# Two-layer network: gated linear attention, S5 scan and gated feed-forward

A Trainium2 kernel in Tile, and a series of changes to it. Each change is traced through the code, then its result is given.

`Stream` loads weight chunks of `[128, 4, 512]` through `nc.sync` and splits each half, unless its chunk is in `self.raw`, into an F32R tile `hi` and a remainder `lo` on the scalar and vector engines. `linear` takes these units in plan order and accumulates three matmuls per contraction tile of a split unit (two activation halves against `hi`, one against `lo`) in PSUM tiles of tag `lin`, with one of tag `big` in a closing block; an `evac` function then reads the sums. Between units `pump` advances the generators in `self.urgent` by one step each and those in `self.bg` within a time budget, so mixer work and activation transposes are issued among the matmuls. The feed-forward layer runs in three parts: `evac_in` builds `a`, a generator in `self.urgent` transposes it into `ah` and `al`, and a second `linear` multiplies those by the output weights. Tile derives every wait for data from the order in which the code issues reads and writes, so a read must be issued after the write that it needs.

## The inputs

The reference program's inputs, by name, type and shape:

~~~text
x: float32 [1, 256, 2048]
norm_gains: float32 [2, 4, 2048]
w_in: float32 [1, 2048, 6160]
w_gate_up: float32 [1, 16, 512]
b_gate: float32 [1, 512]
gla_norm_gain: float32 [1, 1024]
w_out: float32 [1, 2048, 2048]
s5_lambda_re: float32 [1, 128, 64]
s5_lambda_im: float32 [1, 128, 64]
s5_log_step: float32 [1, 128]
s5_b_re: float32 [1, 128, 64, 16]
s5_b_im: float32 [1, 128, 64, 16]
s5_c_re: float32 [1, 128, 16, 64]
s5_c_im: float32 [1, 128, 16, 64]
s5_d: float32 [1, 2048]
w_glu: float32 [1, 2048, 4096]
w_ffn_in: float32 [2, 2048, 11264]
w_ffn_out: float32 [2, 5632, 2048]
~~~

## The kernel

This version passes the check below. Parts that the changes do not touch are left out, as marked.

~~~python
from contextlib import ExitStack
import numpy as np
import concourse.bass as bass
import concourse.tile as tile
from concourse import mybir
F32 = mybir.dt.float32
F32R = mybir.dt.float32r
I32 = mybir.dt.int32
AF = mybir.ActivationFunctionType
ALU = mybir.AluOpType
AX = mybir.AxisListType
PSUM = bass.MemoryType.PSUM
DRAM = bass.MemoryType.DRAM
D = 2048
KT = 16
DFF = 5632
EPS = 1e-6
EXPSET = "natural_log_exp_and_others"
def constants():
    i = np.arange(128)
    s, t = i[:, None], i[None, :]
    cols = [s == t, s >= t, s < t, np.ones((128, 128)), s < t]
    cols.append(s < 64)
    cols.append(s >= 64)
    cols.append(s % 16 == np.arange(16)[None, :])
    lev = [(s // (2 * b) == t // (2 * b)) & (s % (2 * b) < b) & (t % (2 * b) >= b) for b in (64, 32, 16, 8, 4, 2, 1)]
    return {"consts": np.concatenate([np.asarray(c, np.float32) for c in cols], axis=1),
            "masks": np.concatenate([np.asarray(c, np.float32) for c in lev], axis=1)}
C_ID, C_TRI, C_SB, C_ONE, C_PAR = 0, 128, 256, 384, 640
C_M16 = C_PAR + 2
C_W = C_M16 + 16
LOG2E = 1.4426950408889634
LN2 = (0.693145751953125, 1.4286068203094172e-06)
HALFPI = (1.5703125, 4.837512969970703125e-4, 7.549789954891882e-8)
MAGIC = 12582912.0
class Eng:
    def __init__(self, real, least, fixed, per):
        self.real, self.least, self.fixed, self.per, self.ns = real, least, fixed, per, 0.0
    def __getattr__(self, name):
        f = getattr(self.real, name)
        def call(*a, **k):
            out = a[0] if a else k.get("out")
            if hasattr(out, "shape") and name != "dma_start":
                self.ns += max(self.least, self.fixed + self.per * float(np.prod(out.shape[1:])))
            return f(*a, **k)
        return call
class Core:
    def __init__(self, nc):
        self.vector = Eng(nc.vector, 120.0, 70.0, 1.05)
        self.scalar = Eng(nc.scalar, 200.0, 200.0, 0.84)
        self.tensor, self.gpsimd, self.sync = nc.tensor, nc.gpsimd, nc.sync
class Stream:
    def __init__(self, nc, pool, raw_bufs, part_bufs):
        self.nc, self.pool = nc, pool
        self.raw_bufs, self.part_bufs = raw_bufs, part_bufs
        self.plan, self.loaded, self.split, self.used = [], [], [], 0
        self.limit, self.loans, self.lent = None, [], 0
        self.extra = []
        self.raw, self.free = set(), 0
    def add(self, w, k0, n0, kts):
        for c in range(0, kts, 4):
            self.plan.append((w, k0 + c * 128, n0))
    def buffer(self, name):
        return self.pool.tile([128, 4, 512], F32, tag="wraw", name=name, bufs=self.raw_bufs)
    def load(self):
        i = len(self.loaded)
        w, k, n = self.plan[i]
        t = self.buffer(f"wraw{i}")
        for c in ((0, 4),) if i else ((0, 2), (2, 4)):
            a, b = c
            self.nc.sync.dma_start(t[:, a:b], w[k + a * 128:k + b * 128, n:n + 512].rearrange("(c p) n -> p c n", p=128))
        self.loaded.append(t)
    def part(self, tag, name, dt=F32R):
        return self.pool.tile([128, 2, 512], dt, tag=tag, name=name, bufs=self.part_bufs)
    def convert(self, to=None):
        u = len(self.split)
        c, half = divmod(u, 2)
        while len(self.loaded) <= c:
            self.load()
        raw = self.loaded[c][:, 2 * half:2 * half + 2, :]
        if c in self.raw:
            self.split.append((raw, None))
            return
        hi, lo = to or (self.part("whi", f"whi{u}"), self.part("wlo", f"wlo{u}"))
        self.nc.scalar.copy(hi, raw)
        self.nc.vector.tensor_sub(lo, raw, hi.bitcast(F32))
        self.split.append((hi, lo))
        if half:
            self.reload()
    def fill(self, upto):
        upto = min(upto, 2 * len(self.plan))
        while len(self.split) < upto:
            self.convert()
    def fill_extra(self):
        if self.extra and len(self.split) // 2 < len(self.loaded):
            self.convert(self.extra.pop(0))
            return 1
        return 0
    def reload(self):
        end = len(self.plan) if self.limit is None else self.limit
        while True:
            while (self.used if self.free in self.raw else len(self.split)) >= 2 * self.free + 2:
                self.free += 1
            room = self.free + self.raw_bufs
            if len(self.loaded) < min(end, room):
                self.load()
            elif self.loans and len(self.loaded) == end and end + self.lent < room:
                self.loans.pop(0)()
                self.lent += 1
            else:
                break
    def next(self, ahead):
        self.fill(self.used + ahead)
        got, self.split[self.used] = self.split[self.used], None
        self.used += 1
        return got
class Kern:
    def __init__(self, tc, io):
        self.tc, self.nc, self.io = tc, Core(tc.nc), io
        self.bg, self.urgent, self.rest = [], [], []
        self.tail = None
    budget = 500.0
    ahead = 3
    def pump(self):
        v, a = self.nc.vector, self.nc.scalar
        v0, a0 = v.ns, a.ns
        self.step()
        for _ in range(len(self.bg)):
            g = self.bg.pop(0)
            more = True
            while more:
                if v.ns - v0 > self.budget or a.ns - a0 > self.budget:
                    self.bg.insert(0, g)
                    return
                try:
                    more = next(g)
                except StopIteration:
                    g = more = None
            if g is not None:
                self.bg.append(g)
    def step(self):
        self.urgent = [g for g in self.urgent if next(g, self) is not self]
    def products(self, ps, acts, tb, u, part):
        hi, lo = part
        mm = self.nc.tensor.matmul
        if lo is None:
            for kk in range(2):
                k = 2 * u + kk
                mm(ps, lhsT=self.whole[k][:, tb * 128:(tb + 1) * 128], rhs=hi[:, kk, :], start=(k == 0), stop=(k == len(acts) - 1))
            return
        x = [[a[:, tb * 128:(tb + 1) * 128] for a in acts[2 * u + kk]] for kk in range(2)]
        for kk in range(2):
            for part in range(2):
                mm(ps, lhsT=x[kk][part], rhs=hi[:, kk, :], start=(u + kk + part == 0), stop=False)
        for kk in range(2):
            mm(ps, lhsT=x[kk][0], rhs=lo[:, kk, :], start=False, stop=(2 * u + kk == len(acts) - 1))
    def linear(self, blocks, acts, evac, opening=None, mid=None, hooks=None, spare=None):
        nc, ws = self.nc, self.ws
        units = len(acts) // 2
        G = 4
        for bi, nb in enumerate(blocks):
            closing = mid is not None and bi == len(blocks) - 1
            pt = self.plin([128, 2, 512])
            ps = [pt[:, 0, :], self.pbig([128, 512]) if closing else pt[:, 1, :]]
            def mm(tb, uu, part):
                self.products(ps[tb], acts, tb, uu, part)
            given = 0
            if closing and spare:
                ws.extra += spare()
            u = opening(mm) if bi == 0 and opening else 0
            end = units - G if closing else units
            while u < end:
                if bi == 0 and hooks and u in hooks:
                    hooks[u]()
                ws.reload()
                p = ws.next(self.ahead)
                mm(0, u, p)
                mm(1, u, p)
                if bi == 0 and hooks and u + 0.5 in hooks:
                    hooks[u + 0.5]()
                u += 1
                if closing and ws.extra:
                    ws.fill(ws.used + 4 + given)
                    given += ws.fill_extra()
                if u < units:
                    self.pump()
            if closing:
                ws.reload()
                parts = [ws.next(G - j) for j in range(G)]
                nc.scalar.preload_act_table(AF.Sqrt)
                for j in range(G):
                    mm(0, u + j, parts[j])
                if ws.limit is None:
                    ws.fill(ws.used + max(1, given))
                evac(nb, 0, ps[0])
                for j in range(G - 1):
                    mm(1, u + j, parts[j])
                mid()
                mm(1, units - 1, parts[-1])
                self.tail = lambda: evac(nb, 1, ps[1])
            else:
                evac(nb, 0, ps[0])
                evac(nb, 1, ps[1])
                self.pump()
    def pairwise(self, blocks, acts, evac, hooks):
        ws = self.ws
        pt = [self.plin([128, 2, 512]) for _ in blocks]
        n, units = 0, len(acts) // 2
        for c in range(0, units, 2):
            for nb, p in zip(blocks, pt):
# ... lines 211 to 220 left out
                if c + 2 == units:
                    for tb in range(2):
                        evac(nb, tb, p[:, tb, :])
                    self.pump()
    def uid(self):
        self._n = getattr(self, "_n", 0) + 1
        return self._n
    def rstds(self, sums, width=D, between=None):
        nc = self.nc
        vs = [self.pool.tile([128, 4], F32, tag="rs", name=f"rs{self.uid()}", bufs=6) for _ in sums]
        cols = [[v[:, i:i + 1] for i in range(4)] for v in vs]
        for ss, (s, q, r, t) in zip(sums, cols):
            nc.vector.tensor_reduce(s, ss, axis=AX.X, op=ALU.add)
        for s, q, r, t in cols:
            nc.scalar.activation(q, s, AF.Sqrt, scale=1.0 / width, bias=self.eps)
        for s, q, r, t in cols:
            nc.vector.tensor_scalar(t, s, 1.0 / width, EPS, op0=ALU.mult, op1=ALU.add)
        if between:
            between()
        for s, q, r, t in cols:
            nc.vector.reciprocal(r, q)
        for s, q, r, t in cols:
            nc.vector.scalar_tensor_tensor(t, r, t, r, op0=ALU.mult, op1=ALU.mult)
        for s, q, r, t in cols:
            nc.vector.tensor_scalar(t, t, -0.5, 1.5, op0=ALU.mult, op1=ALU.add)
        for s, q, r, t in cols:
            nc.vector.tensor_mul(r, r, t)
        return [r for s, q, r, t in cols]
    def split_to(self, hi, lo, src, scale=None):
        nc = self.nc
        if scale is None:
            nc.scalar.copy(hi, src)
            nc.vector.tensor_sub(lo, src, hi.bitcast(F32))
        else:
            nc.scalar.activation(hi, src, AF.Identity, scale=scale)
            nc.vector.scalar_tensor_tensor(lo, src, scale, hi.bitcast(F32), op0=ALU.mult, op1=ALU.subtract)
    def new_x(self):
        self.xh = self.pool.tile([128, 16, 256], F32R, tag="XH", name=f"xh{self.uid()}")
        self.xl = self.pool.tile([128, 16, 256], F32R, tag="XL", name=f"xl{self.uid()}")
    def gcol(self, layer, n):
        return (layer * 4 + n) * 16
    def turn(self, tb, k4, gcol):
        p = self.pbig([128, 4, 128])
        for j in range(4):
            k = 4 * k4 + j
            self.nc.tensor.transpose(p[:, j, :], self.h[tb][:, k * 128:(k + 1) * 128], self.ident)
        self.turned(p, 4 * k4, slice(tb * 128, (tb + 1) * 128), gcol)
    def turned(self, p, k0, tok, gcol):
        nc = self.nc
        g = [self.gT[:, gcol + k0 + j:gcol + k0 + j + 1] for j in range(4)]
        for j in range(4):
            nc.scalar.activation(self.xh[:, k0 + j, tok], p[:, j, :], AF.Identity, scale=g[j])
        for j in range(4):
            hi = self.xh[:, k0 + j, tok]
            nc.vector.scalar_tensor_tensor(self.xl[:, k0 + j, tok], p[:, j, :], g[j], hi.bitcast(F32), op0=ALU.mult, op1=ALU.subtract)
    def plin(self, shape):
        return self.psum.tile(shape, F32, tag="lin", name=f"lin{self.uid()}", bufs=2)
    def pbig(self, shape):
        return self.psum.tile(shape, F32, tag="big", name=f"big{self.uid()}", bufs=2)
    def post(self, layer, which, final=False, hold=()):
        nc, pool = self.nc, self.pool
        gb = pool.tile([128, D], F32, tag="T8", name=f"gb{self.uid()}", bufs=3)
        nc.gpsimd.dma_start(gb, self.io["norm_gains"][layer, which:which + 1, :].to_broadcast([128, D]))
        yg = [pool.tile([128, D], F32, tag="T8", name=f"yg{self.uid()}", bufs=3) for _ in range(2)]
        ss = [pool.tile([128, 4], F32, tag="ss", name=f"ss{self.uid()}", bufs=4) for _ in range(2)]
        self.hss = [pool.tile([128, 4], F32, tag="hss", name=f"hss{self.uid()}", bufs=4) for _ in range(2)]
        def evac(nb, tb, ps):
            c = slice(nb * 512, (nb + 1) * 512)
            junk = self.junk()
            nc.scalar.activation(junk, ps, AF.Square, accum_out=ss[tb][:, nb:nb + 1])
            nc.vector.tensor_mul(yg[tb][:, c], ps, gb[:, c])
            if nb == 3 and tb == 0:
                close(0)
        def close(tb, r=None, blocks=range(4)):
            if r is None:
                (r,) = self.rstds([ss[tb]])
            def update(nb):
                c = slice(nb * 512, (nb + 1) * 512)
                h, y = self.h[tb][:, c], self.last.get((tb, nb), yg[tb][:, c])
                if final and tb == 0 and nb == 3:
                    nc.scalar.activation(y, y, AF.Identity, scale=r)
                    nc.gpsimd.tensor_add(h, y, h)
                else:
                    nc.vector.scalar_tensor_tensor(h, y, r, h, op0=ALU.mult, op1=ALU.add)
                if final:
                    nc.sync.dma_start(self.io["out"][0, tb * 128:(tb + 1) * 128, c], self.h[tb][:, c])
            for nb in blocks:
                if tb == 0 and nb in hold:
                    self.rest.append(lambda nb=nb: update(nb))
                else:
                    update(nb)
        self.last = {}
        self.close, self.yss = close, ss
        return evac, close, yg, gb, ss
    def junk(self):
        return self.pool.tile([128, 512], F32, tag="junk", name=f"junk{self.uid()}", bufs=1)
    def squares(self, tb, blocks=range(4)):
        for nb in blocks:
            self.nc.scalar.activation(self.junk(), self.h[tb][:, nb * 512:(nb + 1) * 512], AF.Square, accum_out=self.hss[tb][:, nb:nb + 1])
# ... lines 320 to 340 left out
    PARTS = ((0, 4), (4, 8), (8, 11))
    def plan_ffn(self, layer):
        io, ws = self.io, self.ws
        for a, b in self.PARTS:
            for j in range(a, b):
                ws.add(io["w_ffn_in"][layer], 0, j * 512, 16)
                ws.add(io["w_ffn_in"][layer], 0, DFF + j * 512, 16)
            for nb in range(4):
                ws.add(io["w_ffn_out"][layer], a * 512, nb * 512, (b - a) * 4)
    def ffn(self, layer, final, mid, enter):
        nc, tc = self.nc, self.tc
        with ExitStack() as stack:
            fp = ah = al = None
            rs, at = [None, None], {}
            gcol = self.gcol(layer, 2)
            def opening(mm):
                nonlocal fp, ah, al
                ws = self.ws
                parts = [ws.next(2)]
                self.tail()
                self.turn(0, 1, gcol)
                mm(0, 0, parts[0])
                parts.append(ws.next(2))
                mm(0, 1, parts[1])
                self.close(1, *self.rstds([self.yss[1]], between=lambda: ws.fill(ws.used + 2)))
                for j in (2, 3):
                    parts.append(ws.next(1))
                    mm(0, j, parts[j])
                self.turn(1, 0, gcol)
                self.turn(1, 1, gcol)
                for j in range(4):
                    mm(1, j, parts[j])
                    self.turn(j % 2, 2 + j // 2, gcol)
                    ws.fill(ws.used + (j > 0))
                enter()
                fp = stack.enter_context(tc.tile_pool(name=f"ffn{layer}", bufs=1))
                ah = fp.tile([128, 16, 256], F32R, tag="ah", name=f"ah{layer}")
                al = fp.tile([128, 16, 256], F32R, tag="al", name=f"al{layer}")
                return 4
            def stats():
                rs[:] = self.rstds(self.hss)
            def turn_a(a, k):
                yield
                p = self.pbig([128, 2, 4, 128])
                for tb in range(2):
                    for i in range(4):
                        nc.tensor.transpose(p[:, tb, i, :], a[:, tb, i * 128:(i + 1) * 128], self.ident)
                yield
                hi, lo = (t[:, k:k + 4, :].rearrange("p k (b t) -> p b k t", b=2) for t in (ah, al))
                self.split_to(hi, lo, p)
            def move_a(a, k, soon):
                if not soon:
                    yield
                t = fp.tile([128, 4, 4, 2, 32], F32, tag="sq", name=f"sq{self.uid()}", bufs=2)
                for tb in range(2):
                    nc.vector.transpose(t[:, :, :, tb, :], a[:, tb, :].rearrange("p (k q c) -> p k q c", q=4, c=32))
                yield
                m = fp.tile([128, 4, 4, 2, 32], F32, tag="mv", name=f"mv{self.uid()}", bufs=2)
                for i in range(4):
                    for q in range(4):
                        nc.sync.dma_start(m[32 * q:32 * q + 32, :, i], t[32 * i:32 * i + 32, :, q])
                    if not soon or i % 2:
                        yield
                for _ in range(3 if soon else 2):
                    yield
                for tb in range(2):
                    hi, lo = (t[:, k:k + 4, tb * 128:tb * 128 + 128].rearrange("p k (i c) -> p k i c", c=32) for t in (ah, al))
                    self.split_to(hi, lo, m[:, :, :, tb, :])
                    if not soon:
                        yield
            for part, (a0, a1) in enumerate(self.PARTS):
                def evac_in(nb, tb, ps, a0=a0, a1=a1):
                    j, w = nb
                    if w == 0:
                        if tb == 0:
                            while self.urgent:
                                self.step()
                            at[0] = fp.tile([128, 2, 512], F32, tag="a", name=f"a{self.uid()}", bufs=1)
                        nc.scalar.activation(at[0][:, tb, :], ps, AF.Silu, scale=rs[tb])
                        return
                    a = at[0][:, tb, :]
                    nc.vector.scalar_tensor_tensor(a, ps, rs[tb], a, op0=ALU.mult, op1=ALU.mult)
                    if tb == 1:
                        a, k, soon = at[0], 4 * (j - a0), j == a1 - 1
                        self.urgent.append(move_a(a, k, soon) if final and not (soon and a1 - a0 < 4) else turn_a(a, k))
                self.linear([(j, w) for j in range(a0, a1) for w in range(2)], self.acts_x(), evac_in,
                            opening=opening if part == 0 else None, hooks={4.5: lambda: self.squares(0), 5.5: lambda: self.squares(1), 6.5: stats} if part == 0 else None)
                acts = [(ah[:, k, :], al[:, k, :]) for k in range(4 * (a1 - a0))]
                if part == 2:
                    self.got["in"] = True
                    if layer == 0:
                        self.ws.limit = self.glu_chunk
                if part == 0:
                    evac, close, yg, gb, ss = self.post(layer, 3, final, (2,) if final else ())
                    self.yg = yg
                def evac_out(nb, tb, ps, part=part):
                    y = yg[tb][:, nb * 512:(nb + 1) * 512]
                    if part == 0:
                        nc.scalar.copy(y, ps)
                        return
                    nc.vector.tensor_add(y, ps, y)
                    if part == 2:
                        nc.scalar.activation(self.junk(), y, AF.Square, accum_out=ss[tb][:, nb:nb + 1])
                        while self.rest:
                            self.rest.pop(0)()
                        z = y
                        if nb == 3 and not (final and tb == 0):
                            z = self.last[tb, nb] = ps
                        gain = lambda: nc.vector.tensor_mul(z, y, gb[:, nb * 512:(nb + 1) * 512])
                        if final and nb == 3 and tb == 1:
                            self.rest.append(gain)
                        else:
                            gain()
                        if nb == 3 and tb == 0:
                            close(0)
                self.linear(range(4), acts, evac_out, mid=mid if part == 2 else None)
    def build(self):
        nc, tc, io = self.nc, self.tc, self.io
        with tc.tile_pool(name="main", bufs=1) as pool, \
                tc.tile_pool(name="psum", bufs=2, space=PSUM) as psum, \
                tc.tile_pool(name="dram", bufs=1, space=DRAM) as dram, \
# ... lines 462 to 466 left out
            def enter():
                self.pools.close()
                self.sp = self.pools.enter_context(tc.tile_pool(name="s5a", bufs=1))
                self.got = {}
                self.budget = 700.0
                self.bg.append(self.s5_prep())
            self.ffn(0, False, lambda: self.squares(0, (0, 1)), enter)
            assert not self.bg
            self.ahead = 3
            self.layer1()
            self.ffn(1, True, lambda: None, self.pools.close)
            self.tail()
            self.close(1, *self.rstds([self.yss[1]], between=self.rest.pop()))
    def start(self):
        nc, io, pool = self.nc, self.io, self.pool
        self.eps = pool.tile([128, 1], F32, name="eps")
# ... lines 483 to 485 left out
        self.sel = pool.tile([128, C_W - C_PAR], F32, name="sel")
        ident = self.ident = pool.tile([128, 128], F32, name="ident")
        g = self.junk()[:, 0:128]
        nc.sync.dma_start(ident, io["consts"][:, C_ID:C_ID + 128])
        self.h = [pool.tile([128, D], F32, name=f"h{tb}") for tb in range(2)]
        for nb in range(4):
            for tb in range(2):
                nc.sync.dma_start(self.h[tb][:, nb * 512:(nb + 1) * 512], io["x"][0, tb * 128:(tb + 1) * 128, nb * 512:(nb + 1) * 512])
            if nb == 0:
                nc.sync.dma_start(g, io["norm_gains"].rearrange("l n (k p) -> (l n k) p", p=128))
            if nb < 3:
                self.ws.load()
        nc.sync.dma_start(self.sel, io["consts"][:, C_PAR:])
        self.gT = pool.tile([128, 128], F32, name="gT")
        self.gains = g
        self.new_x()
        self.hss = [pool.tile([128, 4], F32, tag="hss", name=f"hss_{tb}", bufs=4) for tb in range(2)]
    IN_ORDER = (3072, 3584, 4096, 4608, 5120, 5632, 0, 1024, 2048, 512, 1536, 2560)
    def t4(self, shape, what, dt=F32):
        return self.mp.tile(shape, dt, tag="T4", name=f"{what}{self.uid()}", bufs=6)
    def layer0(self):
        nc, tc, pool, io = self.nc, self.tc, self.pool, self.io
        nc.scalar.preload_act_table(AF.Sqrt)
        mp = self.pools.enter_context(tc.tile_pool(name="mix0", bufs=1))
        self.mp = mp
        self.cst = mp.tile([128, C_PAR - C_TRI], F32, name="cst")
        nc.sync.dma_start(self.cst, io["consts"][:, C_TRI:C_PAR])
        self.ones = self.cst[:, C_ONE - C_TRI:C_ONE - C_TRI + 128]
        self.og = mp.tile([128, 2, 8, 256], F32R, name="og")
        self.S = mp.tile([128, 3, 8, 128], F32, tag="S", name="S")
        self.qd = [mp.tile([128, 4, 2, 128], F32, name=f"qd{i}") for i in range(2)]
        for t in self.qd:
            nc.gpsimd.memset(t, 0.0)
        self.os = None
        self.got = {}
        rs, sc = [None, None], [None, None]
        def turn4(k4):
# ... lines 523 to 525 left out
                    k = 4 * k4 + j
                    nc.tensor.transpose(p[:, j, tb * 128:(tb + 1) * 128], self.h[tb][:, k * 128:(k + 1) * 128], self.ident)
            if k4 == 0:
                q = self.pbig([128, 128])
                nc.tensor.transpose(q, self.gains, self.ident)
                nc.vector.tensor_copy(self.gT, q)
            self.turned(p, 4 * k4, slice(0, 256), 0)
        def stats():
            rs[:] = self.rstds(self.hss)
            for t in range(2):
                s = mp.tile([128, 2], F32, name=f"sc{t}")
                nc.vector.tensor_scalar_mul(s[:, 0:1], rs[t], 64 ** -0.5)
                nc.vector.tensor_scalar_mul(s[:, 1:2], rs[t], 128 ** -0.5)
                sc[t] = s
            nc.scalar.preload_act_table_set(EXPSET)
        def evac(n0, tb, ps):
            scale = rs[tb]
            if n0 in (3072,):
# ... lines 544 to 546 left out
            if n0 in (5120, 5632):
                return self.gla_gate(n0, tb, ps, scale)
            if n0 in (4096, 4608):
                dst = self.gv[:, tb, n0 - 4096:n0 - 3584]
            else:
                if tb == 0:
                    self.got["open"] = self.t4([128, 2, 512], f"tok{n0}_")
                dst = self.got["open"][:, tb, :]
            nc.scalar.activation(dst, ps, AF.Identity, scale=scale)
            if tb == 1:
                self.got[n0] = self.got.get("open")
        self.gv = pool.tile([128, 2, 1024], F32, tag="T8", name="gv", bufs=3)
        self.sr = pool.tile([128, 2, 1024], F32, tag="T8", name="sr", bufs=3)
        self.bg += [self.gla(rs), self.gla_levels(), self.sb_group(0), self.sb_group(1)]
        self.linear(self.IN_ORDER, self.acts_x(), evac, hooks={0: lambda: turn4(0), 1: lambda: turn4(1), 3: lambda: turn4(2), 5: lambda: turn4(3),
                                                                   4.5: lambda: self.squares(0), 5.5: lambda: self.squares(1), 6.5: stats})
        evac, close, yg, gb, ss = self.post(0, 1)
        self.run_until("gla")
        while self.os is None:
            self.pump()
        acts = [(o[:, 0, k, :], o[:, 1, k, :]) for o in (self.og, self.os) for k in range(8)]
        self.pairwise(range(2), acts, evac, {8: lambda: self.run_until("sb0"), 12: lambda: self.run_until("sb1")})
        self.ahead = 4
        self.linear(range(2, 4), acts, evac, mid=lambda: self.turn(0, 0, self.gcol(0, 2)),
                    spare=lambda: [[self.t4([128, 2, 512], "hl", F32R) for _ in range(2)] for _ in range(3)])
    def acts_x(self):
        return [(self.xh[:, k, :], self.xl[:, k, :]) for k in range(16)]
    def run_until(self, key):
        while key not in self.got:
            assert self.bg
            self.pump()
    def need(self, *keys):
        while not all(k in self.got for k in keys):
            yield
    def feat(self, src, dst):
# ... lines 582 to 589 left out
    def softplus_neg_abs(self, dst, src):
        nc = self.nc
        nc.scalar.activation(dst, src, AF.Abs)
        nc.scalar.activation(dst, dst, AF.Exp, scale=-1.0)
        nc.scalar.activation(dst, dst, AF.Ln, bias=1.0)
    def gla_gate(self, n0, tb, ps, rs):
        nc = self.nc
        n = n0 - 5120
        if "grow" not in self.got:
            g = self.got["grow"] = self.t4([128, 1024], "grow")
            nc.gpsimd.dma_start(g, self.io["gla_norm_gain"].to_broadcast([128, 1024]))
        x = self.sr[:, tb, n:n + 512]
        nc.scalar.activation(x, ps, AF.Silu, scale=rs)
        nc.vector.tensor_mul(x, x, self.got["grow"][:, n:n + 512])
        if tb == 1:
            nc.scalar.preload_act_table_set(EXPSET)
            self.got[n0] = True
    def gla(self, rs):
        nc, io, mp, pool = self.nc, self.io, self.mp, self.pool
        while rs[1] is None:
            yield
        wlg = self.t4([128, 1024], "wlr")
        nc.gpsimd.memset(wlg, 0.0)
        wl = wlg[:, 0:512].rearrange("p (c n) -> p c n", c=16)
        nc.sync.dma_start(wl[:, :, 0:16], io["w_in"][0][:, 6144:6160].rearrange("(c p) n -> p c n", p=128))
        wgu = wlg[:, 512:1024]
        for q in range(4):
            nc.sync.dma_start(wgu[32 * q:32 * q + 16], io["w_gate_up"][0])
        bg = mp.tile([128, 4], F32, name="bg")
        nc.sync.dma_start(bg, io["b_gate"].rearrange("o (f p) -> p (o f)", p=128))
        self.msk = mp.tile([128, 896], mybir.dt.int8, name="msk")
        mf = self.t4([128, 896], "mf")
        nc.sync.dma_start(mf, io["masks"])
        yield
        nc.scalar.copy(self.msk, mf)
        dg = self.t4([128, 2, 128], "dg")
        for tb in range(2):
            nc.vector.tensor_scalar_mul(dg[:, tb, :], self.ident, rs[tb])
        yield
        yield
        p = self.pbig([128, 512])
        for k in range(0, 16, 4):
            for i, x in enumerate((self.xh, self.xl)):
                for q in range(4):
                    nc.tensor.matmul(p[32 * q:32 * q + 32, 0:256], lhsT=wl[:, k + q, :], rhs=x[:, k + q, :].bitcast(F32), start=(k + i == 0), stop=(k == 12 and i == 1), skip_group_check=True)
        p2 = self.pbig([128, 512])
        for tb in range(2):
            nc.tensor.matmul(p2[:, tb * 128:(tb + 1) * 128], lhsT=self.ones, rhs=dg[:, tb, :], start=True, stop=True)
        yield
        lr = self.t4([128, 2, 256], "lr")
        nc.scalar.copy(lr[:, 0, :], p[:, 0:256])
        nc.vector.tensor_mul(lr[:, 1, :], lr[:, 0, :], p2[:, 0:256])
        yield
        z = self.t4([128, 4, 256], "gz")
        p = self.pbig([128, 4, 256])
        for f in range(4):
            nc.tensor.matmul(p[:, f, :], lhsT=wgu[:, f * 128:(f + 1) * 128], rhs=lr[:, 1, :], start=True, stop=True)
        yield
        for f in range(4):
            nc.scalar.activation(z[:, f, :], p[:, f, :], AF.Identity, bias=bg[:, f:f + 1])
        e = self.t4([128, 4, 256], "ge")
        self.softplus_neg_abs(e, z)
        yield
        nc.vector.scalar_tensor_tensor(z, z, 0.0, e, op0=ALU.min, op1=ALU.subtract)
        self.cum = cum = self.t4([128, 4, 256], "cum")
        one = self.ones
        for f in range(4):
            for tb in range(2):
# ... lines 658 to 660 left out
        yield from self.need(3072)
        self.gqT = qT = self.t4([128, 4, 256], "gqT")
        q = self.got.pop(3072)
        yield from self.feat(q, qT)
        yield from self.need(3584)
        self.gkT = kT = self.t4([128, 4, 256], "gkT")
        k = self.got.pop(3584)
        yield from self.feat(k, kT)
        self.got["qk"] = True
        yield
        S = [self.S[:, i] for i in range(3)]
# ... lines 672 to 679 left out
        d = mp.tile([128, 2, 8], F32, name="qk")
# ... lines 681 to 696 left out
            def later(x):
                return x.rearrange("p h (n two b) -> p h n two b", two=2, b=b)[:, :, :, 1, :]
# ... lines 699 to 709 left out
        o = pool.tile([128, 2, 1024], F32, tag="T8", name="go", bufs=3)
        oss = mp.tile([128, 16], F32, name="oss")
# ... lines 712 to 724 left out
        v = mp.tile([128, 4, 16], F32, name="ors")
# ... lines 726 to 768 left out
            def view(t):
                return t.rearrange("p f (n w) -> p (f n) w", w=2 * b)
# ... lines 771 to 789 left out
    def sb_group(self, g):
# ... lines 791 to 802 left out
        W = []
# ... lines 804 to 834 left out
        if self.os is None:
            self.os = mp.tile([128, 2, 8, 256], F32R, tag="S", name="os")
# ... lines 837 to 844 left out
    def s5_prep(self):
# ... lines 846 to 849 left out
        self.win_d = dram.tile([16, 8, 2, 64, 128], F32, name="win_d")
        self.e_d = dram.tile([2, 64, 64, 288], F32, name="e_d")
        self.t_d = dram.tile([16, 8, 128, 128], F32, name="t_d")
        bb_d = dram.tile([2, 64, 64, 64], F32, name="bb_d")
        def st(what):
            return sp.tile([128, 2048], F32, tag="st", name=f"{what}{self.uid()}", bufs=2)
        def pw(shape, what):
            return sp.tile(shape, F32, tag="pw", name=f"{what}{self.uid()}", bufs=4)
# ... lines 858 to 866 left out
        lam = sp.tile([128, 2, 9, 64], F32, tag="lam", name="lam", bufs=1)
# ... lines 868 to 925 left out
        L = [[lam[:, ri, mm] for mm in range(9)] for ri in range(2)]
# ... lines 927 to 968 left out
        self.lam8 = sp.tile([128, 4, 64], F32, name="lam8")
        dp = sp.tile([128, 16], F32, name="dp")
# ... lines 971 to 977 left out
        l16 = self.lam16 = sp.tile([128, 4, 64], F32, name="lam16")
# ... lines 979 to 988 left out
        B = st("B").rearrange("g (r h p) -> g r h p", r=2, h=16)
# ... lines 990 to 1011 left out
        def flush():
            while late:
                late.pop(0)()
        win_g = self.win_d.rearrange("h j e g x -> (e g) h j x")
        def put(d, p0, o):
            for e in range(2):
                dma(d[e, p0:p0 + o.shape[1]].rearrange("p g x -> g p x"), o[64 * e:64 * e + 64])
# ... lines 1019 to 1027 left out
        C = st("C").rearrange("g (r p h) -> g r p h", r=2, p=64)
# ... lines 1029 to 1054 left out
        def fetch(k):
            for d, s in ((t[:, 0:1152], self.e_d), (t[:, 1152:1408], bb_d)):
                n = d.shape[1]
                dma(d, s.rearrange("e p g x -> (e p) (g x)")[:, n * k:n * k + n])
# ... lines 1059 to 1104 left out
        t = self.pool.tile([128, 2, 2048], F32, tag="XH", name="ring23")
# ... lines 1106 to 1108 left out
        t = self.pool.tile([128, 4, 1024], F32, tag="XL", name="t0")
# ... lines 1110 to 1114 left out
        self.e_load(2, sp.tile([128, 4, 2, 144], F32, tag="lam", name="e2", bufs=1))
        def loan(u):
            self.wt.append(self.s5_load("w", u, self.ws.buffer(f"w{u}").rearrange("p c n -> p (c n)")))
# ... lines 1118 to 1126 left out
    def e_load(self, kt, t):
        self.e_at[kt] = t
        self.nc.sync.dma_start(t.rearrange("p q r x -> p (q r x)"), self.e_d.rearrange("e p g x -> (e p) (g x)")[:, 1152 * kt:1152 * kt + 1152])
        self.Et[kt] = [t[:, q] for q in range(4)]
    def e_halves(self, kt, ts):
        self.Et[kt], self.e_at[kt] = [], ts
        for i, t in enumerate(ts):
            self.nc.sync.dma_start(t.rearrange("p q r x -> p (q r x)"), self.e_d.rearrange("e p g x -> (e p) (g x)")[:, 1152 * kt + 576 * i:1152 * kt + 576 * i + 576])
            self.Et[kt] += [t[:, 0], t[:, 1]]
    def layer1(self):
        nc, tc, pool, ws = self.nc, self.tc, self.pool, self.ws
        un, ring, wt = self.yg, self.ring, self.wt
        def normed(tb, nb, r, eng):
            o, i = (t[tb][:, nb * 512:(nb + 1) * 512] for t in (un, self.h))
            if eng is nc.scalar:
                eng.activation(o, i, AF.Identity, scale=r)
            else:
                eng.tensor_scalar_mul(o, i, r)
# ... lines 1145 to 1161 left out
        def t8(name):
            return pool.tile([128, 2048], F32, tag="T8", name=name, bufs=3)
        Tt, Et = self.Tt, self.Et
        def load_t(kt, t):
            n = t.shape[1] // 1024
            t = t.rearrange("p (k x) -> p k x", k=n)
            self.s5_load("t", kt, t, n)
            for i in range(n):
                Tt[kt + i] = t[:, i].rearrange("p (g x) -> p g x", g=8)
        def e_slot(t):
            return t[:, 0:1152].rearrange("p (q r x) -> p q r x", q=4, r=2)
        def part(what, i):
            return ws.part(("whi", "wlo")[i % 2], f"{what}{i}_", F32).rearrange("p c n -> p (c n)")
        wt.append(self.s5_load("w", 7, t8("w7")))
        for kt in range(4, 10):
            load_t(kt, part("t", kt))
        s5 = self.pools.enter_context(tc.tile_pool(name="s5b", bufs=1))
        def u4(name, dt=F32):
            return s5.tile([128, 1024], dt, tag="U", name=name, bufs=4)
        U = {}
        X = s5.tile([128, 4224], F32, tag="X", name="X").rearrange("p (c r g) -> p c r g", c=33, r=2)
# ... lines 1183 to 1185 left out
        def scan(hf):
# ... lines 1187 to 1196 left out
            def pairs(c):
                l = [lam8[:, a, :, g].unsqueeze(1).to_broadcast([128, 15, 2, 32]) for a in range(2)]
                t = [u4(f"pt{hf}{c}{i}") if hf or c == 3 else part(f"pt{hf}{c}", i) for i in range(2)]
                t = [x[:, 0:960].rearrange("p (c r g) -> p c r g", r=2, g=32) for x in t]
                return step(l, X[:, c:c + 29:2, :, g], X[:, c - 1:c + 28:2, :, g], t)
            yield from pairs(2)
            lam = [lam16[:, a, :, g] for a in range(2)]
            for c in range(4, 32, 2):
                t = s5.tile([128, 2, 2, 32], F32, tag=f"sc{hf}", name=f"sc{hf}_{c}", bufs=2)
                yield from step(lam, X[:, c, :, g], X[:, c - 2, :, g], [t[:, 0], t[:, 1]])
            yield from pairs(3)
        def steps(sc, n, other=None):
            for _ in range(n):
                for i in range(4):
                    next(sc, None)
                    if other is not None and i > 1:
                        next(other, None)
        def tile_of(G):
            return (self.pbig if G < 2 else self.plin)
        def stage_a(G, tb):
            if tb == 0:
                Vt[G] = tile_of(G)([128, 4, 256])
            p = Vt[G]
            for k in range(4):
                kt = 4 * G + k
                nc.tensor.transpose(p[:, k, tb * 128:(tb + 1) * 128], un[tb][:, kt * 128:(kt + 1) * 128], self.ident)
        def stage_v(G):
            p = Vt[G]
            v = Vt[G] = part("v", G).rearrange("p (k e x) -> p k e x", k=4, e=2)
            for k in range(4):
                dst = v[:, k].rearrange("p e (h j) -> p j (e h)", j=8)
                nc.vector.transpose(dst, p[:, k].rearrange("p (c j) -> p j c", j=8)[:, ::-1])
        def stage_b(G):
            p = tile_of(G)([128, 4, 2, 128])
            for k in range(4):
                for e in range(2):
                    nc.tensor.transpose(p[:, k, e, :], Vt[G][:, k, e, :], self.ident)
            U[G] = u4(f"U{G}").rearrange("p (k e x) -> p k e x", k=4, e=2)
            nc.scalar.copy(U[G], p)
# ... lines 1236 to 1326 left out
        def high(*Gs):
            for G in Gs:
                for k in (0, 2):
                    nc.scalar.copy(self.xh[:, 4 * G + k:4 * G + k + 2], g[G][:, k:k + 2])
        def low(*Gs):
            for G in Gs:
                for k in (0, 2):
                    s = slice(4 * G + k, 4 * G + k + 2)
                    nc.vector.tensor_sub(self.xl[:, s], g[G][:, k:k + 2], self.xh[:, s].bitcast(F32))
# ... lines 1336 to 1342 left out
        def later(G):
            def f():
                out(G)
                high(G)
                low(G)
            return f
        def first(G):
            def f():
                high(G)
                low(G)
            return f
        self.glu(s5, {6: later(2), 7: later(3), 9: first(0), 11: first(1)})
    def glu(self, s5, hooks):
        nc, ws = self.nc, self.ws
        got = {}
        def evac(nb, tb, ps):
            j, w = nb
            if w == 0:
                if tb == 0:
                    got["s"] = s5.tile([128, 2, 512], F32, tag="U", name=f"gsg{self.uid()}", bufs=4)
# ... lines 1363 to 1374 left out
        def spare():
            t = [self.sp.tile([128, 4, 512], F32R, tag="st", name=f"hl{i}", bufs=2) for i in range(2)]
            t = [x[:, i:i + 2, :] for x in t for i in (0, 2)]
            x = s5.tile([128, 4224], F32R, tag="X", name="hlx")
            t += [x[:, i:i + 1024].rearrange("p (c n) -> p c n", c=2) for i in range(0, 4096, 1024)]
            return list(zip(t[::2], t[1::2]))
# ... lines 1381 to 1384 left out
INPUTS = ("x", "norm_gains", "w_in", "w_gate_up", "b_gate", "gla_norm_gain", "w_out", "s5_lambda_re", "s5_lambda_im",
# ... lines 1386 to 1396 left out
def kernel(**inputs):
# ... lines 1398 to 1401 left out
    io = {n: nc.dram_tensor(n, a.shape, mybir.dt.from_np(a.dtype), kind="ExternalInput").ap() for n, a in arrays.items()}
    io["out"] = nc.dram_tensor("out", (1, 256, D), F32, kind="ExternalOutput").ap()
# ... lines 1404 to 1407 left out
~~~

## The check

Each version is built for the chip and then run in the instruction-level simulator with its race detector on. The run must end, and the outputs must be finite and agree with the reference within bounds. A version can fail by a data race (a PSUM bank conflict among them), a semaphore race, a deadlock, NaN or inf, wrong values, a read of memory that it has not written, or a refusal by the build. The simulator fills memory that was never written with NaN and refuses most reads of bytes that still belong to an earlier tile. Tile gives a tile its slot at its first write; tiles of one tag take their slots in the order in which the code first writes them, while other ready work may be reordered; a deadlock over slots is found when the kernel is built.

## Change 1, to the kernel above

~~~diff
--- before.py
+++ after.py
@@ -148,12 +148,12 @@
                 k = 2 * u + kk
                 mm(ps, lhsT=self.whole[k][:, tb * 128:(tb + 1) * 128], rhs=hi[:, kk, :], start=(k == 0), stop=(k == len(acts) - 1))
             return
-        x = [[a[:, tb * 128:(tb + 1) * 128] for a in acts[2 * u + kk]] for kk in range(2)]
         for kk in range(2):
-            for part in range(2):
-                mm(ps, lhsT=x[kk][part], rhs=hi[:, kk, :], start=(u + kk + part == 0), stop=False)
-        for kk in range(2):
-            mm(ps, lhsT=x[kk][0], rhs=lo[:, kk, :], start=False, stop=(2 * u + kk == len(acts) - 1))
+            k = 2 * u + kk
+            xh, xl = (a[:, tb * 128:(tb + 1) * 128] for a in acts[k])
+            mm(ps, lhsT=xh, rhs=hi[:, kk, :], start=(k == 0), stop=False)
+            mm(ps, lhsT=xh, rhs=lo[:, kk, :], start=False, stop=False)
+            mm(ps, lhsT=xl, rhs=hi[:, kk, :], start=False, stop=(k == len(acts) - 1))
     def linear(self, blocks, acts, evac, opening=None, mid=None, hooks=None, spare=None):
         nc, ws = self.nc, self.ws
         units = len(acts) // 2
@@ -388,9 +388,8 @@
                 yield
                 hi, lo = (t[:, k:k + 4, :].rearrange("p k (b t) -> p b k t", b=2) for t in (ah, al))
                 self.split_to(hi, lo, p)
-            def move_a(a, k, soon):
-                if not soon:
-                    yield
+            def move_a(a, k):
+                yield
                 t = fp.tile([128, 4, 4, 2, 32], F32, tag="sq", name=f"sq{self.uid()}", bufs=2)
                 for tb in range(2):
                     nc.vector.transpose(t[:, :, :, tb, :], a[:, tb, :].rearrange("p (k q c) -> p k q c", q=4, c=32))
@@ -399,15 +398,13 @@
                 for i in range(4):
                     for q in range(4):
                         nc.sync.dma_start(m[32 * q:32 * q + 32, :, i], t[32 * i:32 * i + 32, :, q])
-                    if not soon or i % 2:
-                        yield
-                for _ in range(3 if soon else 2):
                     yield
+                yield
+                yield
                 for tb in range(2):
                     hi, lo = (t[:, k:k + 4, tb * 128:tb * 128 + 128].rearrange("p k (i c) -> p k i c", c=32) for t in (ah, al))
                     self.split_to(hi, lo, m[:, :, :, tb, :])
-                    if not soon:
-                        yield
+                    yield
             for part, (a0, a1) in enumerate(self.PARTS):
                 def evac_in(nb, tb, ps, a0=a0, a1=a1):
                     j, w = nb
@@ -421,8 +418,7 @@
                     a = at[0][:, tb, :]
                     nc.vector.scalar_tensor_tensor(a, ps, rs[tb], a, op0=ALU.mult, op1=ALU.mult)
                     if tb == 1:
-                        a, k, soon = at[0], 4 * (j - a0), j == a1 - 1
-                        self.urgent.append(move_a(a, k, soon) if final and not (soon and a1 - a0 < 4) else turn_a(a, k))
+                        self.urgent.append((move_a if final and j < a1 - 1 else turn_a)(at[0], 4 * (j - a0)))
                 self.linear([(j, w) for j in range(a0, a1) for w in range(2)], self.acts_x(), evac_in,
                             opening=opening if part == 0 else None, hooks={4.5: lambda: self.squares(0), 5.5: lambda: self.squares(1), 6.5: stats} if part == 0 else None)
                 acts = [(ah[:, k, :], al[:, k, :]) for k in range(4 * (a1 - a0))]
@@ -529,6 +525,7 @@
                 q = self.pbig([128, 128])
                 nc.tensor.transpose(q, self.gains, self.ident)
                 nc.vector.tensor_copy(self.gT, q)
+                self.ws.fill(1)
             self.turned(p, 4 * k4, slice(0, 256), 0)
         def stats():
             rs[:] = self.rstds(self.hss)
@@ -609,12 +606,10 @@
         while rs[1] is None:
             yield
         wlg = self.t4([128, 1024], "wlr")
-        nc.gpsimd.memset(wlg, 0.0)
-        wl = wlg[:, 0:512].rearrange("p (c n) -> p c n", c=16)
-        nc.sync.dma_start(wl[:, :, 0:16], io["w_in"][0][:, 6144:6160].rearrange("(c p) n -> p c n", p=128))
-        wgu = wlg[:, 512:1024]
-        for q in range(4):
-            nc.sync.dma_start(wgu[32 * q:32 * q + 16], io["w_gate_up"][0])
+        wl = wlg[:, 0:256].rearrange("p (c n) -> p c n", c=16)
+        nc.sync.dma_start(wl, io["w_in"][0][:, 6144:6160].rearrange("(c p) n -> p c n", p=128))
+        wgu = wlg[0:16, 512:1024]
+        nc.sync.dma_start(wgu, io["w_gate_up"][0])
         bg = mp.tile([128, 4], F32, name="bg")
         nc.sync.dma_start(bg, io["b_gate"].rearrange("o (f p) -> p (o f)", p=128))
         self.msk = mp.tile([128, 896], mybir.dt.int8, name="msk")
@@ -622,23 +617,26 @@
         nc.sync.dma_start(mf, io["masks"])
         yield
         nc.scalar.copy(self.msk, mf)
+        wp = self.t4([128, 2, 16, 16], "wlr_split", F32R)
+        self.split_to(wp[:, 0], wp[:, 1], wl)
         dg = self.t4([128, 2, 128], "dg")
         for tb in range(2):
             nc.vector.tensor_scalar_mul(dg[:, tb, :], self.ident, rs[tb])
         yield
         yield
         p = self.pbig([128, 512])
-        for k in range(0, 16, 4):
-            for i, x in enumerate((self.xh, self.xl)):
-                for q in range(4):
-                    nc.tensor.matmul(p[32 * q:32 * q + 32, 0:256], lhsT=wl[:, k + q, :], rhs=x[:, k + q, :].bitcast(F32), start=(k + i == 0), stop=(k == 12 and i == 1), skip_group_check=True)
+        n = 0
+        for k in range(16):
+            for w, x in ((0, self.xh), (1, self.xh), (0, self.xl)):
+                nc.tensor.matmul(p[0:16, 0:256], lhsT=wp[:, w, k, :], rhs=x[:, k, :], start=(n == 0), stop=(n == 47))
+                n += 1
         p2 = self.pbig([128, 512])
         for tb in range(2):
-            nc.tensor.matmul(p2[:, tb * 128:(tb + 1) * 128], lhsT=self.ones, rhs=dg[:, tb, :], start=True, stop=True)
-        yield
-        lr = self.t4([128, 2, 256], "lr")
-        nc.scalar.copy(lr[:, 0, :], p[:, 0:256])
-        nc.vector.tensor_mul(lr[:, 1, :], lr[:, 0, :], p2[:, 0:256])
+            nc.tensor.matmul(p2[0:16, tb * 128:(tb + 1) * 128], lhsT=self.ones[:, 0:16], rhs=dg[:, tb, :], start=True, stop=True)
+        yield
+        lr = self.t4([16, 2, 256], "lr")
+        nc.scalar.copy(lr[:, 0, :], p[0:16, 0:256])
+        nc.vector.tensor_mul(lr[:, 1, :], lr[:, 0, :], p2[0:16, 0:256])
         yield
         z = self.t4([128, 4, 256], "gz")
         p = self.pbig([128, 4, 256])
~~~

The change reorders the `products` matmuls, rebuilds the low-rank gate from F32R halves on 16 partitions, calls `ws.fill(1)` early, and gives each part's last chunk to `turn_a`. Two things are to be checked: whether the six `T4` slots still serve every tile in order with `wlr_split` added, and whether `turn_a` writes the last chunk of `ah` and `al` before the matmuls that read it.

`gla` writes its first `T4` tiles in the order `wlr`, `mf`, `wlr_split`, `dg`, `lr`, `gz`. The copy into `self.msk` is the only read of `mf`; the 48 matmuls of the `k` loop read `wlr_split`, and two `p2` matmuls read `dg`. None of these reads needs a `T4` tile written after `dg`, and all are issued before `gz` is written. A tile waiting for one of those slots cannot hold up its release, so `wlr_split` closes no circle. `wgu` and `lr` are fully written on the 16 partitions that the `z` matmuls contract.

`linear` pumps once after a part's last `evac_in` and once before each later output unit, so u + 1 steps precede unit u. `turn_a` has two yields: step 2 issues the transposes and step 3 `split_to`, before unit 2. The last chunk is read in units 6 and 7, or 4 and 5 in the three-chunk part.

In the reordered loop of `products` only the first matmul of `k == 0` sets `start`, and only the last `xl` matmul sets `stop`, so each sum stays one group.

Verdict: it passes the check.

Result: the version passed the check.

## Change 2, on top of change 1

~~~diff
--- before.py
+++ after.py
@@ -406,7 +406,7 @@
                     self.split_to(hi, lo, m[:, :, :, tb, :])
                     yield
             for part, (a0, a1) in enumerate(self.PARTS):
-                def evac_in(nb, tb, ps, a0=a0, a1=a1):
+                def evac_in(nb, tb, ps, a0=a0):
                     j, w = nb
                     if w == 0:
                         if tb == 0:
@@ -418,7 +418,7 @@
                     a = at[0][:, tb, :]
                     nc.vector.scalar_tensor_tensor(a, ps, rs[tb], a, op0=ALU.mult, op1=ALU.mult)
                     if tb == 1:
-                        self.urgent.append((move_a if final and j < a1 - 1 else turn_a)(at[0], 4 * (j - a0)))
+                        self.urgent.append((move_a if final else turn_a)(at[0], 4 * (j - a0)))
                 self.linear([(j, w) for j in range(a0, a1) for w in range(2)], self.acts_x(), evac_in,
                             opening=opening if part == 0 else None, hooks={4.5: lambda: self.squares(0), 5.5: lambda: self.squares(1), 6.5: stats} if part == 0 else None)
                 acts = [(ah[:, k, :], al[:, k, :]) for k in range(4 * (a1 - a0))]
~~~

In the final layer the change sends the last chunk of each part through `move_a`, as the earlier chunks already are, instead of `turn_a`. Two things are to be checked: whether the single-slot tile `a` is read by `nc.vector.transpose` before its next tile is written, and whether `move_a` issues its `split_to` into `ah` and `al` before `linear` issues the matmuls that read those columns.

`a` has `bufs=1`, and `move_a` reads it with two `nc.vector.transpose` calls in its second step. The next `a` tile is made in `evac_in` at `w == 0`, after `while self.urgent:` has run every queued generator to its end. Both reads are issued before that tile's first write, so this place holds.

Part 0 of the final layer has four chunks, so 16 activations and 8 output units. Its last chunk has `k` = 12 and is read in units 6 and 7. `linear` pumps once after the last `evac_in` and once before each output unit from 1 on, so seven steps precede unit 6.

In `move_a`, step 1 stops at the first `yield`, step 2 transposes, steps 3 to 6 issue the DMA groups, steps 7 and 8 stop at the bare yields, and only steps 9 and 10 call `split_to`. Unit 6 therefore reads `ah` column 12 with no write issued and nothing to wait for. The `ffn` pool opens after `enter()` has closed the mixer's pools, so those bytes still belong to an earlier tile, such as an `hl` of `s5a`; a chip would multiply stale data.

Verdict: it reads memory that it has not written, or goes out of bounds.

Result: the version read memory that it had not written, or went out of bounds.

~~~text
RuntimeError: Attempt to read data for sbuf tensor ah1_11390 (id: 1531) accessed memory that's potentially conflicting with
  - hl0_11058 (line 1374, 
~~~

## Change 3, on top of change 1

~~~diff
--- before.py
+++ after.py
@@ -388,25 +388,8 @@
                 yield
                 hi, lo = (t[:, k:k + 4, :].rearrange("p k (b t) -> p b k t", b=2) for t in (ah, al))
                 self.split_to(hi, lo, p)
-            def move_a(a, k):
-                yield
-                t = fp.tile([128, 4, 4, 2, 32], F32, tag="sq", name=f"sq{self.uid()}", bufs=2)
-                for tb in range(2):
-                    nc.vector.transpose(t[:, :, :, tb, :], a[:, tb, :].rearrange("p (k q c) -> p k q c", q=4, c=32))
-                yield
-                m = fp.tile([128, 4, 4, 2, 32], F32, tag="mv", name=f"mv{self.uid()}", bufs=2)
-                for i in range(4):
-                    for q in range(4):
-                        nc.sync.dma_start(m[32 * q:32 * q + 32, :, i], t[32 * i:32 * i + 32, :, q])
-                    yield
-                yield
-                yield
-                for tb in range(2):
-                    hi, lo = (t[:, k:k + 4, tb * 128:tb * 128 + 128].rearrange("p k (i c) -> p k i c", c=32) for t in (ah, al))
-                    self.split_to(hi, lo, m[:, :, :, tb, :])
-                    yield
             for part, (a0, a1) in enumerate(self.PARTS):
-                def evac_in(nb, tb, ps, a0=a0, a1=a1):
+                def evac_in(nb, tb, ps, a0=a0):
                     j, w = nb
                     if w == 0:
                         if tb == 0:
@@ -418,7 +401,7 @@
                     a = at[0][:, tb, :]
                     nc.vector.scalar_tensor_tensor(a, ps, rs[tb], a, op0=ALU.mult, op1=ALU.mult)
                     if tb == 1:
-                        self.urgent.append((move_a if final and j < a1 - 1 else turn_a)(at[0], 4 * (j - a0)))
+                        self.urgent.append(turn_a(at[0], 4 * (j - a0)))
                 self.linear([(j, w) for j in range(a0, a1) for w in range(2)], self.acts_x(), evac_in,
                             opening=opening if part == 0 else None, hooks={4.5: lambda: self.squares(0), 5.5: lambda: self.squares(1), 6.5: stats} if part == 0 else None)
                 acts = [(ah[:, k, :], al[:, k, :]) for k in range(4 * (a1 - a0))]
~~~

The change deletes `move_a` and transposes every activation chunk of both layers on the TensorEngine through `turn_a`. Two things are to be checked: whether the two `big` slots in PSUM can serve the `turn_a` tiles of the final layer alongside its other `pbig` tiles, and whether each chunk of `ah` and `al` is written before the output matmuls that read it.

A `turn_a` tile is `[128, 2, 4, 128]` in F32, 4096 bytes per partition. Two such `big` slots and two `lin` slots of `[128, 2, 512]` fill eight 2 KiB banks, the number that the Trainium skill gives in "PSUM — Partial Sum Buffer". Step 2 writes the tile with eight transposes and step 3 reads it in `split_to`, which waits only for work issued before it: those transposes and the older accesses of the same `ah` and `al` bytes. `evac_in` empties `self.urgent` at each `w == 0`, so one `turn_a` is open at a time. `turn` in `opening` evacuates its tile through `turned` in the same call, and the closing `ps[1]` is taken in the fourth output block of part 2, after the last `turn_a` has ended. No slot waits on a tile behind it.

A chunk that is not last gets eight pumps before the next `w == 0` evacuation and needs three. The last chunk's third step comes before output unit 2, while its columns are read in units 6 and 7, or 4 and 5 in part 2. `a1` has no reader left inside `evac_in`.

Verdict: it passes the check.

Result: the version passed the check.

## Change 4, on top of change 1

~~~diff
--- before.py
+++ after.py
@@ -418,7 +418,7 @@
                     a = at[0][:, tb, :]
                     nc.vector.scalar_tensor_tensor(a, ps, rs[tb], a, op0=ALU.mult, op1=ALU.mult)
                     if tb == 1:
-                        self.urgent.append((move_a if final and j < a1 - 1 else turn_a)(at[0], 4 * (j - a0)))
+                        self.urgent.append(turn_a(at[0], 4 * (j - a0)))
                 self.linear([(j, w) for j in range(a0, a1) for w in range(2)], self.acts_x(), evac_in,
                             opening=opening if part == 0 else None, hooks={4.5: lambda: self.squares(0), 5.5: lambda: self.squares(1), 6.5: stats} if part == 0 else None)
                 acts = [(ah[:, k, :], al[:, k, :]) for k in range(4 * (a1 - a0))]
~~~

The change makes `evac_in` queue `turn_a` for every chunk in both layers and leaves `move_a` defined but uncalled. Two things are to be checked: whether every `turn_a` reaches its `split_to` into `ah` and `al` before the output matmuls read that chunk, and whether the `big` slots taken by `turn_a` in the final layer are always released to the `pbig` tiles that follow.

`turn_a` yields once at its start and once after its transposes, so its third step issues `split_to`. After the `evac_in` call that queues it, `linear` pumps once; the following block pumps before each unit from 1 on. The third step thus falls before unit 2 of that block. For a chunk inside a part that block is an input block, and `while self.urgent:` at `w == 0` would finish anything left. For the last chunk it is the first output block, whose units 6 and 7 (8 units, parts 0 and 1) or 4 and 5 (6 units, part 2) read the columns. Every write of `ah` and `al` is issued before its read.

`pbig` has two slots. A `turn_a` tile is written by eight transposes in step 2 and last read by the scalar and vector instructions of `split_to` in step 3. Those wait only for work issued before them, the transposes and the older accesses of the same `ah` and `al` bytes, never for a later `big` tile. The next final-layer `pbig` after the last `turn_a` is the closing `ps[1]`, three output blocks later. `move_a` is never called, so its `sq` and `mv` tiles are never made.

Verdict: it passes the check.

Result: the version passed the check.

## Change 5, on top of change 1

~~~diff
--- before.py
+++ after.py
@@ -56,7 +56,6 @@
         self.plan, self.loaded, self.split, self.used = [], [], [], 0
         self.limit, self.loans, self.lent = None, [], 0
         self.extra = []
-        self.raw, self.free = set(), 0
     def add(self, w, k0, n0, kts):
         for c in range(0, kts, 4):
             self.plan.append((w, k0 + c * 128, n0))
@@ -78,9 +77,6 @@
         while len(self.loaded) <= c:
             self.load()
         raw = self.loaded[c][:, 2 * half:2 * half + 2, :]
-        if c in self.raw:
-            self.split.append((raw, None))
-            return
         hi, lo = to or (self.part("whi", f"whi{u}"), self.part("wlo", f"wlo{u}"))
         self.nc.scalar.copy(hi, raw)
         self.nc.vector.tensor_sub(lo, raw, hi.bitcast(F32))
@@ -99,9 +95,7 @@
     def reload(self):
         end = len(self.plan) if self.limit is None else self.limit
         while True:
-            while (self.used if self.free in self.raw else len(self.split)) >= 2 * self.free + 2:
-                self.free += 1
-            room = self.free + self.raw_bufs
+            room = len(self.split) // 2 + self.raw_bufs
             if len(self.loaded) < min(end, room):
                 self.load()
             elif self.loans and len(self.loaded) == end and end + self.lent < room:
~~~

The change removes `raw` and `free` from `Stream`, so `convert` always splits a chunk and `reload` computes `room` from `len(self.split) // 2`. Two things are to be checked: whether no remaining code sets or reads `raw` or `free` or depends on unsplit chunks, and whether the new `room` lets `load` and the loans take a `wraw` slot only after its earlier tile's reads are issued.

`products` still opens with `if lo is None:` and there multiplies `self.whole[k]`. The only code that appended a unit with `None` as `lo` was `self.split.append((raw, None))` in `convert`, which is deleted. Every unit now carries a `lo`, so every product reads `acts`, in layer 1 the halves `xh` and `xl`.

`layer1` fills those halves by hooks: `{6: later(2), 7: later(3), 9: first(0), 11: first(1)}`. `first(0)` and `first(1)` call `high` and `low` for k = 0 to 7 at counts 9 and 11, which suits a product that takes those k from `self.whole`. Counts 9 and 11 exceed the 8 units of a `linear` block, so they belong to `pairwise`, whose products start at `c` = 0 with k = 0 and 1, before any of the four hooks. The matmul now reads `xh[:, 0]` with no write issued. Tag `XH` has one slot, last filled by `ring23`, and those bytes are still `ring23`'s. The simulator refuses the read; a chip would multiply S5 data.

The new `room` is harmless: `len(self.split) // 2` counts chunks whose two halves have both been read by the copy and subtraction, so a `wraw` slot is reused only after them.

Verdict: it reads memory that it has not written, or goes out of bounds.

Result: the version read memory that it had not written, or went out of bounds.

~~~text
RuntimeError: Attempt to read data for sbuf tensor xh419_9740 (id: 1335) accessed memory that's potentially conflicting with
  - ring23_8947 (line 1097, 
~~~
